# A change to a kernel

A Trainium2 kernel in raw Bass. Each change is traced through the code before it is run; then its result is given, and at the end why.

## The inputs

From the reference program:

~~~python
D_MODEL = 1024
BATCH = 1
SEQ = 512
DEPTH = 1
CTX_LEN = 256
GRID_W = 64
N_HEADS = 8
HEAD_DIM = 64
D_ATT = N_HEADS * HEAD_DIM
WIN_ROWS_MAX = 8
WIN_COLS = 16
D_CONV = 512
CONV_WIDTH = 31
N_GROUPS = 4
EXPERTS_PER_GROUP = 8
N_EXPERTS = N_GROUPS * EXPERTS_PER_GROUP
TOP_K_IN_GROUP = 2
D_EXPERT = 512
MOE_BLOCK = 128
NORM_EPS = 1e-6
NEG_INF = -1e30
Q0 = 0
K0 = Q0 + D_ATT
V0 = K0 + D_ATT
GLU0 = V0 + D_ATT
GA0 = GLU0 + 2 * D_CONV
GB0 = GA0 + D_MODEL
D_IN = GB0 + D_MODEL
MIX_WIDTH = D_MODEL
POOL_WIDTH = MIX_WIDTH // 2
POOL_WINDOWS = (2, 4, 8, 16)
N_POOL_GROUPS = len(POOL_WINDOWS)
POOL_GROUP_WIDTH = POOL_WIDTH // N_POOL_GROUPS
ATTN_WIDTH = MIX_WIDTH - POOL_WIDTH
N_HEADS_2 = ATTN_WIDTH // HEAD_DIM
IN_WIDTH = POOL_WIDTH + 3 * ATTN_WIDTH + N_HEADS_2
D_FF = 4 * D_MODEL
BLOCK_Q = 128
LN_EPS = 1e-5
NEG_INF_2 = -1e30
ALPHA = float((2.0 * DEPTH) ** 0.25)
BETA = float((8.0 * DEPTH) ** -0.25)
_drawn_inputs = setup_inputs
def setup_inputs(seed=0):
    out = dict(first_inputs(seed))
    for name, value in second_inputs(seed + 1).items():
        if name != "x":
            out[name + "_2"] = value
    return out
def setup_inputs(seed=0):
    import zlib
    import numpy as np
    out = dict(_drawn_inputs(seed))
    spreads = {}
    factors = {'ctx': 2.951,
     'b_mod': 4.598,
     'norm_mix': 8.0,
     'rpb': 8.0,
     'conv_b': 8.0,
     'conv_ln_g': 8.0,
     'conv_ln_b': 8.0,
     'norm_ffn': 3.773,
     'b_router_group': 8.0,
     'b_router_expert': 8.0,
     'final_norm': 2.734,
     'b_f_2': 64.0,
     'pool_scale_2': 3.064,
     'ln2_b_2': 2.667}
    for name, (base, spread) in spreads.items():
        noise = np.random.default_rng([zlib.crc32(name.encode()), seed]).standard_normal(out[name].shape)
        drawn = base * np.exp(spread * noise) if base else spread * noise
        out[name] = __import__('jax').numpy.asarray(drawn.astype(out[name].dtype))
    for name, factor in factors.items():
        out[name] = (out[name] * factor).astype(out[name].dtype)
    return out
~~~

## The kernel

This version passes the check below. Parts that the changes do not touch are left out, as marked.

~~~python
from contextlib import ExitStack
import concourse.bass as bass
from concourse import mybir
F32 = mybir.dt.float32
F32R = mybir.dt.float32r
I32 = mybir.dt.int32
U32 = mybir.dt.uint32
ALU = mybir.AluOpType
ACT = mybir.ActivationFunctionType
AX = mybir.AxisListType
P = 128
D = 1024
SEQ = 512
CTX = 256
KC = D // P
# ... lines 16 to 20 left out
LN_EPS = 1e-5
# ... lines 22 to 40 left out
def mixer_stage(nc, cst, x_mid, mod_col, cols, flex, g_hi, g_lo, vals, kq, spare, stream, split, halves, route, w,
                dram, sems, kept_sems, expert_landed):
    used = []
    with ExitStack() as ctx:
        def sb(name, shape, dt=F32):
            return ctx.enter_context(nc.sbuf_tensor("mixer_" + name, shape, dt))
        def sem(name):
            used.append(sems.enter_context(nc.semaphore("mixer_" + name)))
            return used[-1]
        def kept_sem(name):
            return kept_sems.enter_context(nc.semaphore("mixer_" + name))
        bank = [ctx.enter_context(nc.psum_tensor(f"mixer_bank{i}", [P, 512], F32)) for i in range(8)]
        ident, ones = cst["ident"], cst["ones"]
# ... lines 54 to 60 left out
        c_wide = sb("c_wide", [P, D])
# ... lines 62 to 74 left out
        V_BMOD, V_NORM, V_CB, V_CG, V_CO = 0, 48, 56, 60, 64
        early = [vals[:, 2048:4096], flex[:, 2048:4096], flex[:, 0:2048], kq[:, 0:2048],
# ... lines 77 to 96 left out
        mean_t, rstd = flex[:, 4096:4608], flex[:, 4608:5120]
# ... lines 98 to 102 left out
        offset = table[:, 2724:2760]
# ... lines 104 to 127 left out
        def reads_upto(engine, t):
            return sum(1 for (s, _) in TILES[:t + 1] if READER[names[s]] == engine)
# ... lines 130 to 147 left out
        BY_DVE = (4, 5, 6, 3, 7)
# ... lines 149 to 198 left out
        scaled = sem("scaled")
        athi_done = sem("athi_done")
        atlo_done = sem("atlo_done")
        mean_ready = sem("mean_ready")
        cent_ready = sem("cent_ready")
        csq_ready = sem("csq_ready")
        ysum_ready = sem("ysum_ready")
# ... lines 206 to 212 stand in the diff
        cvlo_done = sem("cvlo_done")
        ga_done = sem("ga_done")
        gb_done = sem("gb_done")
        m_done = sem("m_done")
# ... lines 217 to 228 left out
        rstd_ready = sem("rstd_ready")
# ... lines 230 to 260 left out
        def _(sp):
            sp.dma_start(cols[:], w["cols"]).then_inc(cols_landed, 16)
            sp.dma_start(c_wide[:], w["c_wide"][:, 0:D]).then_inc(c_landed[0], 16)
            def early_unit(u):
                if u in BY_PE:
                    sp.dma_start(as_k8(early[u]), w_mod[:, :, 256 * u:256 * u + 256]).then_inc(early_landed[u], 16)
                else:
                    sp.dma_start(early[u].rearrange("p (f k) -> p f k", f=2), w_mod_t[u])\
# ... lines 269 to 296 left out
            sp.dma_start(cctx_wide, w["c_wide"][:, D:2 * D]).then_inc(c_landed[1], 16)
# ... lines 298 to 304 left out
            for r, (kind, idx) in enumerate(RING):
                if r < 2:
                    continue
# ... lines 308 to 312 left out
                if kind == "mod":
                    sp.dma_start(raw[r % 2].rearrange("p (f k) -> p f k", f=2), w_mod_t[idx])\
                      .then_inc(raw_landed[r % 2], 16)
                    continue
# ... lines 317 to 330 left out
        def _(pool):
            n = [0]
            def step(ins):
                n[0] += 1
                ins.then_inc(pool_step, 1)
                pool.wait_ge(pool_step, n[0])
            pool.memset(ones[:], 1.0).then_inc(ident_ready, 1)
# ... lines 338 to 347 left out
            pool.wait_ge(early_done, 4 * len(BY_DVE))
# ... lines 349 to 366 left out
        def _(act):
# ... lines 368 to 372 left out
            for c in range(KC):
                act.wait_ge(xt_landed[c // 4], 16)
                act.activation(sq_lat[:, c, :], x_mid[:, c, :], ACT.Square).then_inc(xsq_ready, 1)
# ... lines 376 to 382 left out
            act.activation(rs_col[:], rs_col[:], ACT.Sqrt).then_inc(xstd_ready, 1)
            def h_pair(p):
                act.wait_ge(s1_ready, p + 1)
                for c in (2 * p, 2 * p + 1):
# ... lines 387 to 389 left out
                    act.activation(tmp[c % 2], x_mid[:, c, :], ACT.Identity, scale=s1[:, c:c + 1],
# ... lines 391 to 404 left out
            def read_tile(t):
# ... lines 406 to 416 left out
                else:
                    dst, view = kqv_tile(s, k, t)
                    ins = act.activation(dst, view, ACT.Copy, scale=HD ** -0.5 if name == "q" else 1.0)
                ins.then_inc(read_act, 1)
            for s in range(10):
# ... lines 422 to 428 left out
                if s == 1:
                    act.wait_ge(ct_landed, 16)
                    for c in range(KC):
                        act.activation(sq_ctx[:, c, :], ctx_t[:, c, :], ACT.Square).then_inc(xsq_ready, 1)
                if s == 2:
                    act.wait_ge(xvar_ready, 2)
                    act.activation(rs_ctx, rs_ctx, ACT.Sqrt).then_inc(xstd_ready, 1)
                    for c in range(KC, 2 * KC):
                        ctx_high(c)
            def probabilities(n):
                act.wait_ge(m_ready, n + 1)
                for e in range(2):
                    at = 2 * n + e
                    act.activation(s_t[n % 2][e], s_t[n % 2][e], ACT.Exp, bias=m_neg[:, at:at + 1],
                                   accum_out=r_sum[:, at:at + 1]).then_inc(p_ready, 1)
            def normalised(n):
                act.wait_ge(rinv_ready, n + 1)
                for e in range(2):
                    at = 2 * n + e
                    act.activation(s_t[n % 2][e], s_t[n % 2][e], ACT.Identity, scale=r_inv[:, at:at + 1])\
                       .then_inc(scaled, 1)
# ... lines 450 to 464 left out
            def conv_silu():
                act.wait_ge(cn_ready, 4)
                for c in range(4):
                    act.activation(y_conv[:, c, :], y_conv[:, c, :], ACT.Silu,
                                   scale=cols[:, V_CG + c:V_CG + c + 1], bias=cols[:, V_CO + c:V_CO + c + 1])\
# ... lines 470 to 475 left out
            for n in range(N_IT + 2):
# ... lines 477 to 483 left out
                    att_high(ATT_SPLIT[n])
                if n == 8:
                    for c in range(4):
                        act.wait_ge(cent_ready, c + 1)
# ... lines 488 to 494 stand in the diff
                    read_tile(GATE0 + t)
                    if t % 2:
                        high(12 + t // 2)
                if n == N_IT:
# ... lines 499 to 508 left out
            def residual(c):
                act.wait_ge(read_dve, reads_upto("dve", first_tile[22] + c))
                if c < KC - 1:
                    act.activation(xs[:, c, :], x_mid[:, c, :], ACT.Identity, scale=s2[:, c:c + 1]).then_inc(xs_done, 1)
                if c >= 3:
                    act.wait_ge(rsum_done, c - 2)
                act.activation(sq_new[c % 2] if c else sq_sum, x_mid[:, c, :], ACT.Square).then_inc(rsq_done, 1)
# ... lines 516 to 528 left out
            act.activation(r_std, r_std, ACT.Sqrt).then_inc(rstd_ready, 1)
        @block.vector
        def _(dve):
            n_step = [0]
            def step(ins):
                n_step[0] += 1
                ins.then_inc(dve_step, 1)
                dve.wait_ge(dve_step, n_step[0])
            sums = [0]
            def unit_sum(u, f, which):
# ... lines 539 to 543 left out
                dve.tensor_tensor_reduce(junk[k % 2], early[u][:, 1024 * f:1024 * f + 1024],
                                         (c_wide[:], cctx_wide)[which], 1.0, 0.0, ALU.mult, ALU.add,
                                         early_sum[:, 2 * u + f, which:which + 1]).then_inc(early_done, 1)
            def low(s):
                r = ring_pos["split", s]
                dve.wait_ge(hi_done, s + 1)
                dve.tensor_tensor(w_lo[s % 2][:], raw[r % 2], w_hi[s % 2][:].bitcast(F32), ALU.subtract)\
# ... lines 551 to 553 left out
            def pair_columns(p):
                dve.wait_ge(early_done, sums[0])
                if p in BY_PE:
                    dve.wait_ge(pe_mod_done, BY_PE.index(p) + 1)
# ... lines 558 to 570 left out
            def h_low(c):
                dve.wait_ge(hhi_done, c + 1)
                dve.tensor_tensor(h_lo[:, c, :], tmp[c % 2], h_hi[:, c, :].bitcast(F32), ALU.subtract)\
# ... lines 574 to 587 left out
            dve.tensor_scalar(rs_col[:], bank[5][:, 0:TC], 1.0 / D, NORM_EPS, ALU.mult, ALU.add).then_inc(xvar_ready, 1)
            unit_sum(4, 1, 0)
            dve.wait_ge(xstd_ready, 1)
            step(dve.reciprocal(rs_col[:], rs_col[:]))
# ... lines 592 to 630 left out
            def ctx_low(c):
                dve.wait_ge(hhi_done, c + 1)
                dve.scalar_tensor_tensor(out=gc_lo[:, c - KC, :], in0=tmp[c % 2][:, 0:CTX],
                                         scalar=mod_ctx[:, c - KC:c - KC + 1], in1=gc_hi[:, c - KC, :].bitcast(F32),
                                         op0=ALU.add, op1=ALU.subtract).then_inc(hlo_done, 1)
            def ctx_columns():
                dve.wait_ge(early_done, 4 * len(BY_DVE))
# ... lines 638 to 645 left out
            ctx_sums = [(u, f) for u in BY_DVE for f in range(2)]
# ... lines 647 to 672 left out
            for s in range(10):
# ... lines 674 to 683 left out
                if s == 2:
                    dve.wait_ge(xssq_ready, 2)
                    dve.tensor_scalar(rs_ctx, bank[4][:, 0:CTX], 1.0 / D, NORM_EPS, ALU.mult, ALU.add)\
                        .then_inc(xvar_ready, 1)
                    dve.wait_ge(xstd_ready, 2)
                    step(dve.reciprocal(rs_ctx, rs_ctx))
# ... lines 690 to 710 left out
            def inverse_sums(n):
                dve.wait_ge(p_ready, 2 * n + 2)
                dve.reciprocal(r_inv[:, 2 * n:2 * n + 2], r_sum[:, 2 * n:2 * n + 2]).then_inc(rinv_ready, 1)
# ... lines 714 to 729 left out
            def att_low(pair):
# ... lines 731 to 733 left out
                dve.tensor_tensor(g_lo[:, pair, :], att[pair] if pair < 2 else bank[4][:],
                                  g_hi[:, pair, :].bitcast(F32), ALU.subtract)\
                    .then_inc(atlo_done, 1)
            dve.wait_ge(table_landed, 16)
            for n in range(N_IT + 2):
# ... lines 739 to 766 left out
                if n == TAPS_IT + 1:
                    dve.wait_ge(mean_ready, 1)
                    step(dve.tensor_scalar(mean_t, bank[5][:], 1.0 / 512, None, ALU.mult))
                if n in (TAPS_IT + 1, TAPS_IT + 2):
                    if n == TAPS_IT + 1:
                        dve.wait_ge(tap_done, len(taps))
                    for c in range(2 * (n - TAPS_IT - 1), 2 * (n - TAPS_IT)):
                        dve.tensor_tensor(y_conv[:, c, :], y_conv[:, c, :], mean_t, ALU.subtract)\
                           .then_inc(cent_ready, 1)
                if n == 9:
                    dve.wait_ge(cssq_ready, 1)
                    dve.tensor_scalar(rstd, bank[5][:], 1.0 / 512, NORM_EPS, ALU.mult, ALU.add)\
# ... lines 779 to 786 stand in the diff
                    att_low(ATT_SPLIT[n])
            for c in range(4):
                dve.wait_ge(cvhi_done, c + 1)
                dve.tensor_tensor(by_columns(g_lo[:, 4 + c, :]), by_rows(y_conv[:, c, :]),
                                  by_columns(g_hi[:, 4 + c, :].bitcast(F32)), ALU.subtract).then_inc(cvlo_done, 1)
# ... lines 792 to 799 left out
            def merged_low(c):
                dve.wait_ge(mhi_done, c + 1)
                dve.tensor_tensor(h_lo[:, c, :], m[:, c, :], h_hi[:, c, :].bitcast(F32), ALU.subtract)\
# ... lines 803 to 814 left out
            for s in range(18, NS):
                if s == 22:
                    router_offset()
                if s == 23:
                    dve.wait_ge(offset_ready, 1)
                    dve.tensor_tensor(offset, bank[6][:, 0:36], b_router, ALU.add)
# ... lines 821 to 853 left out
            dve.tensor_scalar(r_std, bank[5][:, 0:TC], 1.0 / D, NORM_EPS, ALU.mult, ALU.add).then_inc(rvar_ready, 1)
            dve.wait_ge(rstd_ready, 1)
            step(dve.reciprocal(r_std, r_std))
# ... lines 857 to 859 left out
            dve.tensor_tensor(logits, logits, offset.unsqueeze(1).to_broadcast([P, TC, 36]), ALU.add)
        @block.tensor
        def _(pe):
            pe.wait_ge(ident_ready, 1)
            pe.wait_ge(silu_ready, 1)
            def modulation(u):
                pe.wait_ge(early_landed[u], 16)
                for k in range(2):
                    for c in range(KC):
                        ins = pe.matmul(pe_sum[u][:, k, :], as_k8(early[u])[:, c, 128 * k:128 * k + 128],
# ... lines 870 to 873 left out
            for t in range(TC):
                ins = pe.matmul(bank[5][:, t:t + 1], sq_lat[:, 0, 128 * t:128 * t + 128], ones[:, 0:1],
# ... lines 876 to 878 left out
            pe.matmul(bank[4][:], ones[:], diag, start=True, stop=True).then_inc(rs_ready, 1)
# ... lines 880 to 908 left out
            def unit(s):
# ... lines 910 to 915 left out
                for t in range(first_tile[s], first_tile[s + 1]):
# ... lines 917 to 939 left out
                    if s == 22 and k == 0:
                        pe.wait_ge(shift_ready, 1)
                        pe.wait_ge(read_act, reads_upto("act", LAST0 - 1))
                        pe.matmul(bank[6][:, 0:36], ones[:], shift_sum, start=True, stop=True).then_inc(offset_ready, 1)
# ... lines 944 to 969 left out
            for s in range(2, 10):
                unit(s)
                if s == 2:
                    pe.wait_ge(xn_done, KC)
                    for c in range(KC):
                        pe.wait_ge(xsq_ready, KC + c + 1)
                        ins = pe.matmul(bank[4][:, 0:CTX], ones[:], sq_ctx[:, c, :], start=(c == 0),
# ... lines 977 to 1001 left out
            def turn(n):
                pe.wait_ge(scaled, 2 * n + 2)
# ... lines 1004 to 1026 left out
            for n in range(N_IT + 2):
# ... lines 1028 to 1034 left out
                if n == TAPS_IT + 1:
                    pe.wait_ge(ysum_ready, 3)
                    pe.matmul(bank[5][:], ones[:], sq[:, 0, :], start=True, stop=True).then_inc(mean_ready, 1)
                if n == 9:
                    pe.wait_ge(csum_ready, 3)
                    pe.matmul(bank[5][:], ones[:], sq[:, 0, :], start=True, stop=True).then_inc(cssq_ready, 1)
# ... lines 1041 to 1045 left out
            for part, (sem_of, count, src) in enumerate(((rsum_done, KC - 2, sq_sum), (rsq_done, KC, sq_new[1]))):
                pe.wait_ge(sem_of, count)
                for t in range(TC):
                    ins = pe.matmul(bank[5][:, t:t + 1], src[:, 128 * t:128 * t + 128], ones[:, 0:1],
# ... lines 1050 to 1053 left out
def moe_stage(nc, cst, x_mid, mod_col, work, first_unit, rest, vals, token_one, kq, spare, stream, split, landed, route,
              w, dram, sems, past_sems, in_landed, in_split):
    with ExitStack() as ctx:
        def sb(name, shape, dt=F32):
            return ctx.enter_context(nc.sbuf_tensor("moe_" + name, shape, dt))
# ... lines 1059 to 1069 left out
        def sem(name):
            return sems.enter_context(nc.semaphore("moe_" + name))
        bank = [ctx.enter_context(nc.psum_tensor(f"moe_bank{i}", [P, 512], F32)) for i in range(8)]
        ident, ones = cst["ident"], cst["ones"]
# ... lines 1074 to 1248 left out
            def step(ins):
                n[0] += 1
                ins.then_inc(pool_step, 1)
                pool.wait_ge(pool_step, n[0])
# ... lines 1253 to 1297 left out
        def _(act_e):
            for n in range(2 * TC):
                act_e.wait_ge(xst_ready, n + 1)
                act_e.activation(h2_rows[:, n // 2, 512 * (n % 2):512 * (n % 2) + 512], bank[4 + n % 4][:], ACT.Identity,
                                 scale=r_std[:, n // 2:n // 2 + 1]).then_inc(xst_evac, 1)
# ... lines 1303 to 1307 left out
            act_e.activation(gexp[:], gexp[:], ACT.Exp)
            act_e.activation(e2[:], e2[:], ACT.Exp).then_inc(gexp_ready, 1)
            def turn(at):
# ... lines 1311 to 1322 left out
                for half in range(2):
                    act_e.activation(y_hi[:, 512 * half:512 * half + 512], bank[6 + half][:], ACT.Identity,
                                     scale=gate_column(at)).then_inc(yhi_done, 1)
# ... lines 1326 to 1336 left out
        def _(dve):
            n = [0]
            def step(ins):
                n[0] += 1
                ins.then_inc(dve_step, 1)
                dve.wait_ge(dve_step, n[0])
# ... lines 1343 to 1351 left out
            step(dve.tensor_scalar(g_one[:], g_one[:], 1.0, -NEG, ALU.subtract, ALU.mult))
# ... lines 1353 to 1386 left out
            dve.tensor_tensor(gexp[:], logits[:, :, 0:4], gmax[:].unsqueeze(2).to_broadcast(by_group), ALU.subtract)
            dve.tensor_tensor(e2[:], emax[:, :, 1:2].rearrange("p t o -> p (t o)"),
                              emax[:, :, 0:1].rearrange("p t o -> p (t o)"), ALU.subtract).then_inc(gd_ready, 1)
# ... lines 1390 to 1393 left out
            def late_blocks():
# ... lines 1395 to 1399 left out
                step(dve.tensor_tensor_scan(more_end[:], ones[:, 0:32], more[:], 0.0, ALU.mult, ALU.add))
                step(dve.tensor_tensor(first[:], more_end[:], more[:], ALU.subtract))
# ... lines 1402 to 1435 left out
            def token_gates():
# ... lines 1437 to 1439 left out
                step(dve.reciprocal(p_group[:], p_group[:]))
                step(dve.reciprocal(den[:], den[:]))
# ... lines 1442 to 1462 left out
            def y_low(at):
                for half in range(2):
                    part_of = slice(512 * half, 512 * half + 512)
                    dve.wait_ge(yhi_done, 2 * turn_no(at) + (half + 1))
                    dve.scalar_tensor_tensor(out=y_lo[:, part_of], in0=bank[6 + half][:], scalar=gate_column(at),
                                             in1=y_hi[:, part_of].bitcast(F32), op0=ALU.mult, op1=ALU.subtract)\
# ... lines 1469 to 1520 left out
            dve.tensor_tensor(first_lo, first_raw, first_hi.bitcast(F32), ALU.subtract).then_inc(in_split, 1)
            added(n_late + (BLOCKS - 1))
        @block.tensor
        def _(pe):
# ... lines 1525 to 1535 left out
            pe.matmul(bank[2][:, 0:256], ones[:], all_chosen, start=True, stop=True)
# ... lines 1537 to 1649 left out
def second_stage(nc, cst, x, mod_col, vec, g_rows, g_hi, g_lo, vals, kq, in_landed, in_split, w, dram,
                 out):
    used = []
    with ExitStack() as ctx:
        def sb(name, shape, dt=F32):
            return ctx.enter_context(nc.sbuf_tensor("second_" + name, shape, dt))
        def sem(name):
            used.append(ctx.enter_context(nc.semaphore("second_" + name)))
            return used[-1]
        bank = [ctx.enter_context(nc.psum_tensor(f"second_bank{i}", [P, 512], F32)) for i in range(8)]
        ident, ones = cst["ident"], cst["ones"]
# ... lines 1661 to 1667 left out
        def tile(a, n):
            return thirds[a // 4096][:, a % 4096:a % 4096 + n]
# ... lines 1670 to 1677 left out
        s_odd, att_even = kq[:, 4096:5120], vals[:, 4096:4608]
        s_t = [[tile(6144 + 512 * e, 512) for e in range(2)], [s_odd[:, 512 * e:512 * e + 512] for e in range(2)]]
        pt_t = pooled[0:2]
        forget = [g_rows[:, 4096 * (h % 2) + 2048 + 512 * (h // 2):4096 * (h % 2) + 2560 + 512 * (h // 2)]
                  for h in range(HEADS)]
# ... lines 1683 to 1689 stand in the diff
        wf_lo = sb("wf_lo", [P, KC, HEADS], F32R)
        r_col = sb("r_col", [P, TC])
        w_pool = tile(11264, 512).rearrange("p (g d) -> p g d", g=4)
        b_forget = sb("b_forget", [HEADS, 1])
        z = att_even[0:HEADS, :]
# ... lines 1695 to 1713 left out
        wflo_done = sem("wflo_done")
        rstd_ready = sem("rstd_ready")
        rcol_ready = sem("rcol_ready")
        xn_done = sem("xn_done")
        sq_ready = sem("c_sq_ready")
# ... lines 1719 to 1725 stand in the diff
        raw_landed = [in_landed] + [sem(f"c_landed{i}") for i in range(1, RAWC)]
        first_hi_part, first_lo_part = [half_of(g_hi, n) for n in range(2)]
        hi_done = sem("c_hi_done")
        lo_done = sem("c_lo_done")
        acc_ready = sem("c_acc_ready")
# ... lines 1731 to 1753 left out
        athi_done = sem("cathi_done")
        atlo_done = sem("catlo_done")
        mix_used = sem("mix_used")
        xp_ready = sem("xp_ready")
# ... lines 1758 to 1764 stand in the diff
        square_done = sem("square_done")
        hidhi_done = sem("hidhi_done")
        hidlo_done = sem("hidlo_done")
        down_ready = sem("down_ready")
# ... lines 1769 to 1806 left out
        def _(sp):
# ... lines 1808 to 1817 left out
                      .then_inc(raw_landed[n % RAWC], 16)
            with sp.Fori(0, 4) as g:
                for j in range(8):
                    sp.wait_ge(lo_done, loop_unit(g, j) + 1)
                    src = w_up[:, :, bass.ds(1024 * g + 256 * j, 256)] if j < 4 else \
# ... lines 1823 to 1829 stand in the diff
        def _(pool):
            n = [0]
            def step(ins):
                n[0] += 1
                ins.then_inc(pool_step, 1)
                pool.wait_ge(pool_step, n[0])
# ... lines 1836 to 1853 left out
        def _(act):
            def split_hi(landed, slot):
                act.wait_ge(raw_landed[slot % RAWC], landed)
                act.activation(w_hi[slot % SPC][:], raw[slot % RAWC][:], ACT.Copy).then_inc(hi_done, 1)
            def first_hi(n):
                if n >= SPC:
# ... lines 1860 to 1865 stand in the diff
                act.activation(sq[:, c, :], x[:, c, :], ACT.Square).then_inc(sq_ready, 1)
            act.wait_ge(side_landed, 32)
# ... lines 1868 to 1875 stand in the diff
            act.wait_ge(act_step, 1)
            act.activation(az, az, ACT.Ln, bias=1.0).then_inc(ln_ready, 1)
            for n in range(4, WOVEN // 2 + 2):
                first_hi(n)
            def pooled_high(g):
                act.wait_ge(py_ready, g + 1)
                act.activation(g_hi[:, g, :], bank[5 if g else 4][:], ACT.Identity,
                               scale=vec["pool_scale"][:, g:g + 1]).then_inc(ghi_done, 1)
            pooled_high(0)
            pooled_high(1)
            def probabilities(n):
                m = 128 * (4 - n % 4)
                act.wait_ge(mb_ready, n + 1)
                for e in range(2):
                    at = 2 * n + e
                    act.activation(s_t[n % 2][e][:, 0:m], s_t[n % 2][e][:, 0:m], ACT.Exp, bias=m_bias[:, at:at + 1],
                                   accum_out=r_sum[:, at:at + 1]).then_inc(p_ready, 1)
            def normalised(n):
                m = 128 * (4 - n % 4)
                act.wait_ge(rinv_ready, n + 1)
                for e in range(2):
                    at = 2 * n + e
                    act.activation(s_t[n % 2][e][:, 0:m], s_t[n % 2][e][:, 0:m], ACT.Identity, scale=r_inv[:, at:at + 1])\
# ... lines 1899 to 1917 left out
                if n >= 5 and n % 4 == 1:
                    att_high(n // 4 - 1)
                for u in splits_after(n):
                    first_hi(u)
            def loop_hi(j):
# ... lines 1923 to 1928 stand in the diff
                    if c < 5:
                        act.wait_ge(cent_ready, 5 * turn + c + 1)
                    else:
                        act.wait_ge(*added(turn, c))
# ... lines 1933 to 1941 stand in the diff
                    if turn == 0:
                        act.wait_ge(x_ready, c + 1)
                        act.activation(x_hi[:, c, :], x[:, c, :], ACT.Copy).then_inc(xhi_done, 1)
            norm_part(0, vec["ln1_g"], vec["ln1_b"])
            def group(g, first):
                for j in range(8):
# ... lines 1948 to 1953 left out
                    for k in range(2):
                        if 1 <= j <= 4:
# ... lines 1956 to 1960 left out
                            act.activation(g_hi[:, t, :], relu_t[k], ACT.Square).then_inc(hidhi_done, 1)
# ... lines 1962 to 1964 left out
            norm_part(1, vec["ln2_g"], vec["ln2_b"])
        @block.vector
        def _(dve):
            n_step = [0]
            def step(ins):
                n_step[0] += 1
                ins.then_inc(dve_step, 1)
                dve.wait_ge(dve_step, n_step[0])
            def split_lo(n, slot):
                dve.wait_ge(hi_done, n + 1)
                dve.tensor_tensor(w_lo[slot % SPC][:], raw[slot % RAWC][:], w_hi[slot % SPC][:].bitcast(F32),
                                  ALU.subtract).then_inc(lo_done, 1)
# ... lines 1977 to 1983 left out
            def x_low(n):
                c = n % KC
                dve.wait_ge(xhi_done, n + 1)
                dve.tensor_tensor(x_lo[:, c, :], x[:, c, :], x_hi[:, c, :].bitcast(F32), ALU.subtract)\
                   .then_inc(xlo_done, 1)
            for c in range(KC):
                dve.wait_ge(xhi_done, c + 1)
                dve.scalar_tensor_tensor(out=x_lo[:, c, :], in0=x[:, c, :], scalar=vec["final_norm"][:, c:c + 1],
                                         in1=x_hi[:, c, :].bitcast(F32), op0=ALU.mult, op1=ALU.subtract)\
                   .then_inc(xlo_done, 1)
            dve.wait_ge(wfhi_done, 1)
            dve.tensor_tensor(wf_lo[:], w_forget[:], wf_hi[:].bitcast(F32), ALU.subtract).then_inc(wflo_done, 1)
# ... lines 1996 to 1998 left out
            dve.wait_ge(pair_ready, 4)
            dve.tensor_tensor(sq[:, 0, :], sq[:, 0, :], sq[:, 2, :], ALU.add)
            step(dve.tensor_tensor(sq[:, 4, :], sq[:, 4, :], sq[:, 6, :], ALU.add))
            dve.tensor_tensor(sq[:, 0, :], sq[:, 0, :], sq[:, 4, :], ALU.add).then_inc(sum_ready, 1)
# ... lines 2003 to 2010 stand in the diff
                k, src = t % 2, bank[bank_no(t)]
                c = 2 * half + k
                dve.wait_ge(acc_ready, t + 1)
                if kind == "v":
# ... lines 2015 to 2018 left out
                elif kind == "q":
                    ins = dve.scalar_tensor_tensor(out=q_t[:, c, :], in0=src[:], scalar=HD ** -0.5, in1=rstd[:],
                                                   op0=ALU.mult, op1=ALU.mult)
                else:
                    ins = dve.tensor_tensor((u_t if kind == "u" else k_t)[:, c, :], src[:], rstd[:], ALU.mult)
# ... lines 2024 to 2029 left out
            step(dve.tensor_tensor(z[:], bank[4][0:HEADS, :], rstd[0:HEADS, :], ALU.mult))
# ... lines 2031 to 2034 left out
            step(dve.reciprocal(inv_count[:], inv_count[:]))
            def pool_sums(g):
                dve.wait_ge(acc_used, 4)
                step(dve.tensor_tensor_scan(cum, ones[:, 0:1].to_broadcast([P, SEQ]), u_t[:, g, :], 0.0,
                                            ALU.mult, ALU.add))
            def pool_windows(g):
                win = 2 << g
                step(dve.tensor_tensor(diff[:, win:SEQ], cum[:, win:SEQ], cum[:, 0:SEQ - win], ALU.subtract))
                step(dve.tensor_tensor(diff[:, 0:win], cum[:, 0:win], inv_count[:, 0:win], ALU.mult))
            def pool_rest(g):
                win = 2 << g
                dve.scalar_tensor_tensor(out=pooled[g][:, win:SEQ], in0=diff[:, win:SEQ], scalar=1.0 / win,
                                         in1=u_t[:, g, win:SEQ], op0=ALU.mult, op1=ALU.subtract)
                dve.tensor_tensor(pooled[g][:, 0:win], diff[:, 0:win], u_t[:, g, 0:win], ALU.subtract)\
                   .then_inc(pooled_ready, 1)
            def pooled_low(g):
                dve.wait_ge(ghi_done, g + 1)
                dve.scalar_tensor_tensor(out=g_lo[:, g, :], in0=bank[5 if g else 4][:],
                                         scalar=vec["pool_scale"][:, g:g + 1],
                                         in1=g_hi[:, g, :].bitcast(F32), op0=ALU.mult, op1=ALU.subtract)\
                   .then_inc(glo_done, 1)
            def forget_sums():
                dve.wait_ge(ln_ready, 1)
                step(dve.scalar_tensor_tensor(out=z[:], in0=z[:], scalar=0.0, in1=az, op0=ALU.min,
                                              op1=ALU.subtract))
                step(dve.tensor_tensor_scan(cf, ones[0:HEADS, 0:1].to_broadcast([HEADS, SEQ]), z[:], 0.0,
# ... lines 2061 to 2077 left out
            def whole_maximum(n):
# ... lines 2079 to 2094 left out
                dve.tensor_tensor(m_bias[:, 2 * n:2 * n + 2], c, m_all[:, 2 * n:2 * n + 2], ALU.subtract)\
                    .then_inc(mb_ready, 1)
            def inverse_sums(n):
                dve.wait_ge(p_ready, 2 * n + 2)
                dve.reciprocal(r_inv[:, 2 * n:2 * n + 2], r_sum[:, 2 * n:2 * n + 2]).then_inc(rinv_ready, 1)
# ... lines 2100 to 2105 left out
            def att_low(pair):
                dve.wait_ge(athi_done, pair + 1)
                dve.tensor_tensor(g_lo[:, 4 + pair, :], bank[4][:], g_hi[:, 4 + pair, :].bitcast(F32),
                                  ALU.subtract).then_inc(atlo_done, 1)
# ... lines 2110 to 2120 left out
            for n in range(N_IT + 2):
# ... lines 2122 to 2148 left out
                if n < KC:
                    dve.scalar_tensor_tensor(out=x[:, n, :], in0=x[:, n, :], scalar=vec["final_norm"][:, n:n + 1],
                                             in1=rstd[:], op0=ALU.mult, op1=ALU.mult).then_inc(xn_done, 1)
# ... lines 2152 to 2161 left out
            def statistics(turn, c):
                if c in (1, 3):
                    x_pair(turn, c // 2)
                elif c == 4:
                    dve.wait_ge(shift_ready, turn + 1)
                    step(dve.tensor_scalar(shift_t, (bank[4], bank[0])[turn][:], 1.0 / 512, None, ALU.mult))
                    dve.wait_ge(*added(turn, 4))
                    for q in range(5):
                        dve.tensor_tensor(x[:, q, :], x[:, q, :], shift_t, ALU.subtract).then_inc(cent_ready, 1)
                    for q in range(5, KC):
                        ins = dve.tensor_tensor(x[:, q, :], x[:, q, :], shift_t, ALU.subtract)
                    step(ins)
                elif c == 5:
                    x_pair(turn, 2)
                    square_pair(turn + 1, 0)
                    square_pair(turn + 1, 1)
                elif c == 6:
                    square_pair(turn + 1, 2)
# ... lines 2180 to 2204 stand in the diff
                if t == TAIL0 + 5:
                    split_lo(loop_unit(0, 0), 0)
            norm_part(0)
            split_lo(loop_unit(0, 1), 1)
            for c in range(KC):
# ... lines 2210 to 2214 left out
            def group(g, first=False, last=False):
                for j in range(8):
                    if j >= (2 if first else 1):
                        split_lo(loop_unit(g, j), j)
                    for k in range(2):
                        if 1 <= j <= 4:
# ... lines 2221 to 2225 left out
                            dve.tensor_tensor(g_lo[:, t, :], hid_t[k], g_hi[:, t, :].bitcast(F32), ALU.subtract)\
# ... lines 2227 to 2233 left out
                for c in range(6, KC):
                    down_added(g, c)
                    if last:
                        statistics(1, c)
            group(0, first=True)
# ... lines 2239 to 2245 stand in the diff
            def shift_sums(turn):
                for p in range(2):
                    pe.wait_ge(xp_ready, 4 * turn + p + 1)
                    ins = pe.matmul((bank[4], bank[0])[turn][:], ones[:], pair_t[p], start=(p == 0), stop=(p == 1))
                ins.then_inc(shift_ready, 1)
            def norm_sums(turn):
# ... lines 2252 to 2254 left out
                pe.matmul(means, ones[:], pair_t[2], start=True, stop=False)
                for p in range(2):
                    pe.wait_ge(pair_ready, 4 * turn + 4 + p + 1)
                    pe.matmul(squares, ones[:], sq[:, 2 * p, :], start=(p == 0), stop=False)
                pe.wait_ge(xp_ready, 4 * turn + 4)
                pe.matmul(means, ones[:], pair_t[3], start=False, stop=True).then_inc(mean_ready, 1)
                for p in range(2, 4):
                    pe.wait_ge(pair_ready, 4 * turn + 4 + p + 1)
                    ins = pe.matmul(squares, ones[:], sq[:, 2 * p, :], start=False, stop=(p == 3))
# ... lines 2264 to 2308 left out
            for n in range(WOVEN // 2):
                pe.wait_ge(lo_done, RAWC + n + 1)
                if n == 0:
# ... lines 2312 to 2318 left out
                    continue
                for t in (2 * n, 2 * n + 1):
# ... lines 2321 to 2324 left out
                    if t == 2:
                        pe.wait_ge(sum_ready, 1)
                        pe.matmul(bank[5][:], ones[:], sq[:, 0, :], start=True, stop=True).then_inc(ssq_ready, 1)
                if n == 1:
                    forget_logits()
                if n == 2:
                    pe.wait_ge(rstd_ready, 1)
                    for t in range(TC):
                        ins = pe.matmul(bank[6][:, t:t + 1], rstd[0:1, 128 * t:128 * t + 128], ones[0:1, 0:1],
# ... lines 2334 to 2420 left out
            def group(g, last=False):
                for j in range(8):
                    pe.wait_ge(lo_done, RAWC + loop_unit(g, j) + 1)
                    if j == 0:
# ... lines 2425 to 2430 left out
                        continue
                    if j == 4:
# ... lines 2433 to 2439 left out
                        continue
# ... lines 2441 to 2457 left out
def build_program(nc, w, out):
    with ExitStack() as ctx:
        def sb(name, shape):
            return ctx.enter_context(nc.sbuf_tensor(name, shape, F32))
        cst = {"ident": sb("ident", [P, P]), "ones": sb("ones", [P, P])}
# ... lines 2463 to 2465 left out
        vec = {"norm_ffn": cols[:, 68:76], "final_norm": cols[:, 76:84], "pool_scale": cols[:, 84:88],
               "ln1_g": cols[:, 88:96], "ln1_b": cols[:, 96:104], "ln2_g": cols[:, 104:112],
               "ln2_b": cols[:, 112:120]}
# ... lines 2469 to 2474 left out
        dram = {"h2": nc.dram_tensor("h2_rows_dram", [SEQ, D], F32),
                "cf": nc.dram_tensor("forget_dram", [1, HEADS, SEQ], F32),
                "shift": nc.dram_tensor("shift_dram", [1, D], F32)}
        with nc.sbuf_tensor("vals", [P, 9 * SEQ], F32) as vals:
# ... lines 2479 to 2481 left out
        kq = ctx.enter_context(nc.sbuf_tensor("kq", [P, 5120], F32))
# ... lines 2483 to 2496 left out
        second_stage(nc, cst, x_mid, mod_col, vec, work, g_hi, g_lo, vals, kq, in_landed, in_split, w, dram, out)
# ... lines 2498 to 2500 left out
def bias_table(rpb):
    import numpy as np
    out = np.full((16, 8, HEADS, 3, 32, 8), NEG, np.float32)
    for kind, (q0, k0) in enumerate(((0, 0), (16, 8), (48, 32))):
        for cq in range(16):
            start = min(max(q0 + cq - WIN // 2, 0), GRID - WIN)
            for ck in range(32):
                if not start <= k0 + ck < start + WIN:
                    continue
# ... lines 2510 to 2513 left out
def kernel(**inputs):
# ... lines 2515 to 2520 left out
    given["x_tc"] = given["x_t"].reshape(D, 8, GRID).transpose(0, 2, 1).reshape(D, SEQ)
# ... lines 2522 to 2538 left out
    out = nc.dram_tensor("out_dram", (D, SEQ), F32, kind="ExternalOutput").ap()
    build_program(nc, args, out)
    r = run_bass_kernel_spmd(nc, [arrays], core_ids=[0])
    return np.ascontiguousarray(r.results[0]["out_dram"].T).reshape(1, SEQ, D)
~~~

## The check

Each version is built for the chip and then run in the instruction-level simulator with its race detector on. The run must end, and the outputs must be finite and agree with the reference within bounds. A version can fail by a data race, a semaphore race, a deadlock, NaN or inf, wrong values, a read of memory that it has not written, or a refusal by the build. The simulator fills memory that was never written with NaN and refuses most reads of bytes that still belong to an earlier tile.

## Change 1, to the kernel above

~~~diff
--- before.py
+++ after.py
@@ -206,7 +206,8 @@
         csum_ready = sem("csum_ready")
         cssq_ready = sem("cssq_ready")
         cvar_ready = sem("cvar_ready")
-        cstd_ready = sem("cstd_ready")
+        cln_ready = sem("cln_ready")
+        crstd_ready = sem("crstd_ready")
         cn_ready = sem("cn_ready")
         silu_done = sem("silu_done")
         cvhi_done = sem("cvhi_done")
@@ -488,7 +489,9 @@
                         act.activation(sq[:, c, :], y_conv[:, c, :], ACT.Square).then_inc(csq_ready, 1)
                 if n == 10:
                     act.wait_ge(cvar_ready, 1)
-                    act.activation(rstd, rstd, ACT.Sqrt).then_inc(cstd_ready, 1)
+                    act.activation(rstd, rstd, ACT.Ln).then_inc(cln_ready, 1)
+                    act.wait_ge(cln_ready, 1)
+                    act.activation(rstd, rstd, ACT.Exp, scale=-0.5).then_inc(crstd_ready, 1)
                 if n == N_IT + 1:
                     conv_high()
                 for t in tiles_done_in(n):
@@ -779,8 +782,7 @@
                        .then_inc(cvar_ready, 1)
                 if 11 <= n < 15:
                     part = slice(128 * (n - 11), 128 * (n - 11) + 128)
-                    dve.wait_ge(cstd_ready, 1)
-                    step(dve.reciprocal(rstd[:, part], rstd[:, part]))
+                    dve.wait_ge(crstd_ready, 1)
                     dve.tensor_tensor(y_conv[:, :, part], y_conv[:, :, part],
                                       rstd[:, part].unsqueeze(1).to_broadcast([P, 4, 128]), ALU.mult).then_inc(cn_ready, 1)
                 if n in ATT_SPLIT:
@@ -1683,7 +1685,9 @@
         relu_t = [tile(512 * i, 512) for i in range(2)]
         hid_t = [tile(1024 + 512 * i, 512) for i in range(2)]
         pair_t = [tile(512 * p, 512) for p in range(4)]
-        shift_t, mean_t, mean_sq = tile(2048, 512), tile(2560, 512), tile(3072, 512)
+        shift_t, mean_sq = tile(2048, 512), tile(3072, 512)
+        BY_DVE = (2, 5)
+        table_in = sb("c_table_in", [P, 1])
         rstd = sb("c_rstd", [P, SEQ])
         w_forget = sb("w_forget", [P, KC, HEADS])
         wf_hi = sb("wf_hi", [P, KC, HEADS], F32R)
@@ -1719,7 +1723,8 @@
         sum_ready = sem("c_sum_ready")
         ssq_ready = sem("c_ssq_ready")
         var_ready = sem("c_var_ready")
-        std_ready = sem("c_std_ready")
+        vln_ready = sem("c_vln_ready")
+        msq_ready = sem("c_msq_ready")
         x_ready = sem("cx_ready")
         xhi_done = sem("cxhi_done")
         xlo_done = sem("cxlo_done")
@@ -1758,7 +1763,8 @@
         shift_ready = sem("shift_ready")
         mean_ready = sem("mean_ready")
         cent_ready = sem("cent_ready")
-        scaled = sem("scaled")
+        mean_off = sem("mean_off")
+        xv_ready = sem("xv_ready")
         u_ready = sem("u_ready")
         hid_ready = sem("hid_ready")
         relu_done = sem("relu_done")
@@ -1823,7 +1829,10 @@
                         w_down[bass.ds(g, 1), :, :, 256 * (j - 4):256 * (j - 4) + 256]
                     sp.dma_start(raw[j % RAWC][:], src).then_inc(raw_landed[j % RAWC], 16)
             for c in range(KC):
-                sp.wait_ge(x_ready, KC + c + 1)
+                if c in BY_DVE:
+                    sp.wait_ge(xv_ready, BY_DVE.index(c) + 1)
+                else:
+                    sp.wait_ge(x_ready, KC + c + 1 - sum(q < c for q in BY_DVE))
                 sp.dma_start(out[128 * c:128 * c + 128, :], x[:, c, :]).then_inc(out_stored, 16)
             sp.wait_ge(out_stored, 16 * KC)
         @block.gpsimd
@@ -1860,6 +1869,11 @@
                     act.wait_ge(acc_ready, tiles_upto(n - SPC + 1))
                 split_hi(16 * (n // RAWC + 1), n)
             act.sem_inc(hi_done, 1)
+            def inverse_root(turn):
+                act.wait_ge(var_ready, turn + 1)
+                act.activation(rstd[:], rstd[:], ACT.Ln).then_inc(vln_ready, 1)
+                act.wait_ge(vln_ready, turn + 1)
+                act.activation(rstd[:], rstd[:], ACT.Exp, scale=-0.5).then_inc(rstd_ready, 1)
             for c in range(KC):
                 act.activation(x_hi[:, c, :], x[:, c, :], ACT.Identity, scale=vec["final_norm"][:, c:c + 1])\
                    .then_inc(xhi_done, 1)
@@ -1868,8 +1882,7 @@
             act.activation(wf_hi[:], w_forget[:], ACT.Copy).then_inc(wfhi_done, 1)
             first_hi(1)
             first_hi(2)
-            act.wait_ge(var_ready, 1)
-            act.activation(rstd[:], rstd[:], ACT.Sqrt).then_inc(std_ready, 1)
+            inverse_root(0)
             first_hi(3)
             act.wait_ge(az_ready, 1)
             act.activation(az, az, ACT.Exp, scale=-1.0).then_inc(act_step, 1)
@@ -1923,6 +1936,7 @@
                 act.wait_ge(acc_ready, TAIL0 + 4 * j + 4)
                 split_hi(loop_landed(0, j), j)
             def norm_part(turn, gain, offset):
+                act.activation(table_in[:], ones[:, 0:1], ACT.Ln)
                 for c in range(KC):
                     if turn == 0 and c == 5:
                         loop_hi(0)
@@ -1933,9 +1947,12 @@
                     act.activation(sq[:, c, :], x[:, c, :], ACT.Square).then_inc(sq_ready, 1)
                 if turn == 0:
                     loop_hi(1)
-                act.wait_ge(var_ready, turn + 2)
-                act.activation(rstd[:], rstd[:], ACT.Sqrt).then_inc(std_ready, 1)
+                act.wait_ge(mean_ready, turn + 1)
+                act.activation(mean_sq, (bank[4], bank[0])[turn][:], ACT.Square, scale=1.0 / D).then_inc(msq_ready, 1)
+                inverse_root(turn + 1)
                 for c in range(KC):
+                    if turn == 1 and c in BY_DVE:
+                        continue
                     act.wait_ge(u_ready, KC * turn + c + 1)
                     act.activation(x[:, c, :], x[:, c, :], ACT.Identity, scale=gain[:, c:c + 1],
                                    bias=offset[:, c:c + 1]).then_inc(x_ready, 1)
@@ -2003,8 +2020,6 @@
             split_lo(2, 2)
             dve.wait_ge(ssq_ready, 1)
             dve.tensor_scalar(rstd[:], bank[5][:], 1.0 / D, NORM_EPS, ALU.mult, ALU.add).then_inc(var_ready, 1)
-            dve.wait_ge(std_ready, 1)
-            dve.reciprocal(rstd[:], rstd[:]).then_inc(rstd_ready, 1)
             dve.wait_ge(rstd_ready, 1)
             def read_tile(t):
                 kind, half = UNITS[t // 2]
@@ -2180,25 +2195,34 @@
                 elif c == 7:
                     x_pair(turn, 3)
                     square_pair(turn + 1, 3)
-            def norm_part(turn):
-                dve.wait_ge(mean_ready, turn + 1)
-                step(dve.tensor_scalar(mean_t, (bank[4], bank[0])[turn][:], 1.0 / D, None, ALU.mult))
-                step(dve.tensor_tensor(mean_sq, mean_t, mean_t, ALU.mult))
-                step(dve.tensor_scalar(mean_sq, mean_sq, LN_EPS, None, ALU.subtract))
+            def norm_part(turn, gain=None, offset=None):
+                mean, square = ((bank[4], bank[5]), (bank[0], bank[1]))[turn]
+                def centred(c):
+                    dve.scalar_tensor_tensor(out=x[:, c, :], in0=mean[:], scalar=-1.0 / D, in1=x[:, c, :],
+                                             op0=ALU.mult, op1=ALU.add).then_inc(mean_off, 1)
+                dve.wait_ge(msq_ready, turn + 1)
+                centred(0)
+                centred(1)
                 dve.wait_ge(ssq_ready, turn + 2)
-                dve.scalar_tensor_tensor(out=rstd[:], in0=(bank[5], bank[1])[turn][:], scalar=1.0 / D, in1=mean_sq,
-                                         op0=ALU.mult, op1=ALU.subtract).then_inc(var_ready, 1)
-                dve.wait_ge(std_ready, turn + 2)
-                step(dve.reciprocal(rstd[:], rstd[:]))
-                step(dve.tensor_tensor(mean_t, mean_t, rstd[:], ALU.mult))
+                step(dve.scalar_tensor_tensor(out=rstd[:], in0=square[:], scalar=1.0 / D, in1=mean_sq,
+                                              op0=ALU.mult, op1=ALU.subtract))
+                dve.tensor_scalar(rstd[:], rstd[:], LN_EPS, None, ALU.add).then_inc(var_ready, 1)
+                early = KC if turn else 6
+                for c in range(2, early):
+                    centred(c)
+                dve.wait_ge(rstd_ready, turn + 2)
                 for c in range(KC + 2):
                     if c < KC:
-                        dve.tensor_tensor(x[:, c, :], x[:, c, :], rstd[:], ALU.mult).then_inc(scaled, 1)
-                    if 1 <= c <= KC:
-                        dve.wait_ge(scaled, KC * turn + c)
-                        dve.tensor_tensor(x[:, c - 1, :], x[:, c - 1, :], mean_t, ALU.subtract).then_inc(u_ready, 1)
+                        dve.wait_ge(mean_off, KC * turn + c + 1)
+                        dve.tensor_tensor(x[:, c, :], x[:, c, :], rstd[:], ALU.mult).then_inc(u_ready, 1)
+                    if early <= c + 5 < KC:
+                        centred(c + 5)
                     if turn == 0 and c >= 2:
                         x_low(KC + c - 2)
+                    if turn == 1 and c - 1 in BY_DVE:
+                        dve.wait_ge(u_ready, KC + c)
+                        dve.tensor_scalar(x[:, c - 1, :], x[:, c - 1, :], gain[:, c - 1:c], offset[:, c - 1:c],
+                                          ALU.mult, ALU.add).then_inc(xv_ready, 1)
             for t in range(TAIL0, TAIL0 + KC):
                 mixed(t)
                 statistics(0, t - TAIL0)
@@ -2239,7 +2263,7 @@
             with dve.Fori(0, 2) as g:
                 group(g + 1)
             group(3, last=True)
-            norm_part(1)
+            norm_part(1, vec["ln2_g"], vec["ln2_b"])
         @block.tensor
         def _(pe):
             pe.sem_inc(down_ready, 8)
~~~

### Trace

1. The hunks in order.
 - Mixer semaphores: `cstd_ready` is replaced by `cln_ready` and `crstd_ready`.
 - Mixer ACT, n == 10: `Sqrt` on `rstd` (`flex[:, 4608:5120]`) becomes `Ln`, a self-wait, then `Exp` with scale -0.5.
 - Mixer DVE, n = 11..14: four stepped reciprocals go; the wait is on `crstd_ready`.
 - Second stage declarations: `mean_t` goes, `BY_DVE = (2, 5)` and a [P, 1] `table_in` come. `std_ready` and `scaled` go; `vln_ready`, `msq_ready`, `mean_off` and `xv_ready` come.
 - SP stores: the wait counts are split between `x_ready` and `xv_ready`.
 - ACT: `inverse_root(turn)`, a table-priming `Ln`, `mean_sq` from PSUM, and a skip of c in `BY_DVE` on turn 1.
 - DVE: the first reciprocal goes; `norm_part` is rewritten around `centred(c)`, which reads bank 4 (turn 0) or bank 0 (turn 1).
 - The last call passes gain and offset.

2. Mixer root. DVE at n == 9 writes `rstd` and increments `cvar_ready`. ACT waits for 1, writes `Ln` in place with `cln_ready`, waits for 1, then runs `Exp` with `crstd_ready`. Is the read-after-write on ACT ordered? The self-wait is on the producing instruction's completion, so yes. exp(-0.5 ln v) is v^-0.5, the former sqrt plus reciprocal. v contains `NORM_EPS` on top of a centred mean square, so it is positive.

3. Mixer DVE without `step`. Does the multiply still see finished `y_conv` writes, now that no local step stands before it? The centring subtracts increment `cent_ready`; ACT waits for `cent_ready` c + 1 and then makes the squares with `csq_ready`. The summation semaphores lead to `cssq_ready`, `cvar_ready` and `crstd_ready`. Lines between the squares and `csum_ready` are left out, but `cssq_ready` comes from a matmul after `csum_ready` 3. The chain therefore reaches the multiply. Parts are columns 0-127, 128-255, 256-383 and 384-511, disjoint, with `cn_ready` reaching 4, the value `conv_silu` awaits. Whether lines 739-766 leaned on the removed steps as fences is not printed.

4. Second stage, first root. DVE writes `rstd` with `var_ready` 1; ACT `inverse_root(0)` waits for 1, increments `vln_ready` to 1, waits for it, and increments `rstd_ready` to 1. DVE keeps `dve.wait_ge(rstd_ready, 1)`, and PE waits for the same. Nobody else increments `rstd_ready` now: the removed reciprocal was the printed DVE producer. ACT sits at the place of the old `Sqrt`, between `first_hi(2)` and `first_hi(3)`, so no new cycle appears.

5. Counts over the turns. `var_ready`: 1, then 2 and 3 from `norm_part(0)` and `(1)`; `inverse_root(turn + 1)` waits for 2 and 3. `vln_ready` waits for 2, 3; `rstd_ready` becomes 2, 3 and DVE waits for `turn + 2`. `msq_ready` goes 1, 2 and DVE waits for `turn + 1`. All agree, with one producing engine per semaphore.

6. The mean square. ACT waits for `mean_ready` turn + 1, which PE posts on the matmul into the means bank with `stop=True`. ACT then reads bank 4 or 0, while PE goes on to the squares bank. The lines naming `means` and `squares` are left out, but the removed DVE code read banks 4/0 as mean and 5/1 as squares. Does DVE read the same bank while ACT does? The PSUM section of the Trainium skill says ACT and DVE reads of one bank and quadrant collide. `dve.wait_ge(msq_ready, turn + 1)` stands ahead of the first `centred(0)`, so the reads are serial.

7. `mean_sq` now changes writer. `tile(3072, 512)` lies outside `pair_t` (0-2047), `relu_t`, `hid_t` and `shift_t` (2048-2559). DVE reads it only after `msq_ready`. The turn 1 rewrite by ACT follows ACT's wait for `var_ready` 2, posted by DVE after the stepped read. An older tenant of those bytes is separated by the PE chain behind `mean_ready`, as far as printed lines show.

8. Does `centred(0)` overwrite `x[:, 0, :]` while ACT still squares it? All eight `Square` instructions precede the `mean_sq` activation on ACT's strict FIFO, and `msq_ready` fires on the latter's completion. The pair sums reading x are on DVE itself, and `xp_ready` 4*turn + 4 precedes `mean_ready`. That closes chunks 0 to 7 alike.

9. The `centred` and multiply order, turn 0. `early` is 6: chunks 0, 1, then 2..5 run before the `rstd_ready` wait. In the loop, c = 0 gives 6 <= 5, false; c = 1 issues `centred(6)`; c = 2 issues `centred(7)`; c = 3 gives 8, out of range. At c = 6 the wait is `mean_off` 7, at c = 7 it is 8, both issued earlier. Turn 1: `early` = 8, all eight run first, waits 9..16 against increments 9..16. No self-deadlock arises.

10. Variance. `square/D - mean_sq` is stepped into `rstd`, then `LN_EPS` is added with `var_ready`. Formerly `mean_sq - eps` was subtracted: the same sum. Then x becomes (x - mean) * rstd, formerly x*rstd - mean*rstd. The algebra holds. Each `scalar_tensor_tensor` has one PSUM input and one SBUF input, which DVE permits.

11. Late bank 4 reads in turn 0. `centred(6)` and `centred(7)` read bank 4 after `u_ready` 1 and 2, when ACT may already have made `x_hi` chunk 0. Can PE begin writing bank 4 for the next group? `x_low(KC)` comes after `centred(7)` on DVE (c = 2: multiply, `centred(7)`, `x_low(8)`), so any PE start gated by `xlo_done` is behind it. A start gated by `xhi_done` alone would not be, but would matter only if the first up tile used bank 4. The printed text shows neither the bank nor the wait (lines 2425-2430). Turn 1 puts its shift sums in bank 0 and its squares in bank 1 as the down tiles finish, which suggests, without proving, that the first up tiles use low banks and the down tiles the others. This stays the open risk.

12. Turn 1 split of the affine step. c - 1 = 2 at c = 3: wait `u_ready` 11, which multiplies 0..2 supply; c - 1 = 5 at c = 6: wait 14. The `tensor_scalar` takes columns 2 and 5 of `ln2_g` and `ln2_b`, fp32 pointer scalars of one dtype. ACT skips those chunks, so no second writer exists. `x_ready` ends at 8 + 6 = 14; SP waits 9, 10, xv 1, 11, 12, xv 2, 13, 14 for c = 0..7. Each value matches the right chunk.

13. Turn 0 handshakes. ACT chunk 0 needs `u_ready` 1; DVE at c = 2 waits for `xhi_done` 9, which follows from it. `loop_hi(1)` precedes the `mean_ready` wait, and before it preceded the `var_ready` wait; its `acc_ready` tile count does not depend on msq. No cycle appears.

14. `table_in` is written by `Ln` of `ones`, which has been filled since the first stage, and is never read. The two writes are separated by ACT's own `vln_ready` waits. Its size is one column. Leftover users of `std_ready`, `scaled` or `mean_t` are not visible in printed lines; line 1899's increment is left out.

15. Weighing. Semaphore counts, values and operand rules all close, and no fault is certain on any schedule. The riskiest new access is the late `centred(6)`/`centred(7)` read of bank 4; `x_low(KC + c - 2)`, placed after it, closes it for a PE start gated by `xlo_done`. Otherwise a PSUM race would be met first. The forecast is a pass.

Verdict before the run: it passes the check (chance of passing: 75 in 100).

### Result

The version passed the check.

## Why change 1 passed

A near version failed with a data race:

~~~text
PsumBankConflict: PSUM bank conflict (core 0): Activation READ(second_bank4) and the earlier DVE READ(second_bank4) both use PSUM bank 4, partitions 0-31, and nothing orders them: the earlier instruction is DVE instruction #1111 and engine Activation is only synchronized with DVE instructions through #1108.
[cut]
~~~

From that version to this one:

~~~diff
--- before.py
+++ after.py
@@ -2201,9 +2201,8 @@
                     dve.scalar_tensor_tensor(out=x[:, c, :], in0=mean[:], scalar=-1.0 / D, in1=x[:, c, :],
                                              op0=ALU.mult, op1=ALU.add).then_inc(mean_off, 1)
-                dve.wait_ge(mean_ready, turn + 1)
+                dve.wait_ge(msq_ready, turn + 1)
                 centred(0)
                 centred(1)
                 dve.wait_ge(ssq_ready, turn + 2)
-                dve.wait_ge(msq_ready, turn + 1)
                 step(dve.scalar_tensor_tensor(out=rstd[:], in0=square[:], scalar=1.0 / D, in1=mean_sq,
                                               op0=ALU.mult, op1=ALU.subtract))
~~~

The place where this could most easily have broken is the turn 0 read of bank 4 by two engines. ACT now forms the mean square with `act.activation(mean_sq, (bank[4], bank[0])[turn][:], ACT.Square, scale=1.0 / D)`. DVE reads the same bank as `in0=mean[:]` in `centred`. Both become possible once PE posts `mean_ready`.

The line that keeps it right is `dve.wait_ge(msq_ready, turn + 1)`, ahead of `centred(0)`. `msq_ready` is incremented by the ACT read itself on completion, so DVE's first read starts afterwards. It also carries the `mean_ready` order, because ACT waited for that first.

The near version let DVE start on `mean_ready` and waited for `msq_ready` only after `centred(0)` and `centred(1)`. Its message names an Activation read and an earlier DVE read of `second_bank4`, partitions 0-31, with nothing ordering them. The ACT instruction is likely the `mean_sq` activation, and DVE #1111 likely one of those two `centred` calls; the message does not give their source lines.

The rule comes from the message and from the Trainium skill's PSUM page alike: two engines may not use one bank and quadrant at once, reads against reads included. By that page the near version could collide on the chip too, wherever the two reads overlap in time (not run).

The trace in hindsight. Step 6 decided it: it asked whether ACT and DVE read the mean bank together and closed it with `dve.wait_ge(msq_ready, turn + 1)` ahead of `centred(0)`. The near version's run confirms that very line for bank 4. Step 11's `u_ready` counts, taken in turn, are one low: `centred(6)` comes after the multiply that posts `u_ready` 2 and `centred(7)` after the one that posts 3, which leaves its argument unchanged. The recounts agree: `mean_off` waits 1 to 8 and 9 to 16, `u_ready` waits 11 and 14, `x_ready` ending at 14.

Steps 3, 6, 7 and 11 rested partly on left-out lines. Step 11 guessed at which banks the first up tiles use. The pass shows that the checker found no conflict from the late `centred(6)` and `centred(7)` reads, nor from the steps removed in the mixer.

To carry over. When a computation on a PSUM result moves to another engine while the first engine still reads that bank, check that a wait on one reader's completion stands before the other's first read; a shared wait on the matmul leaves the two reads unordered.
